# A change to a kernel

A Trainium2 kernel in raw Bass. Each change is traced through the code before it is run; then its result is given, and at the end why.

## The inputs

From the reference program:

~~~python
D_MODEL = 1024
BATCH = 1
SEQ = 512
DEPTH = 2
GRID_W = 64
CTX_LEN = 256
EPS = 1e-6
ATTN_Q_BLOCK = 128
NA_HEADS = 4
NA_HEAD_DIM = 64
NA_WIN_H = 8
NA_WIN_W = 16
NA_WIDTH = NA_HEADS * NA_HEAD_DIM
MLA_HEADS = 4
MLA_Q_RANK = 256
MLA_KV_RANK = 128
MLA_NOPE_DIM = 64
MLA_ROPE_DIM = 32
MLA_V_DIM = 64
MLA_WIDTH = MLA_HEADS * MLA_V_DIM
ROPE_THETA = 10000.0
GLA_HEADS = 4
GLA_DK = 64
GLA_DV = 128
GLA_KW = GLA_HEADS * GLA_DK
GLA_VW = GLA_HEADS * GLA_DV
GLA_GATE_RANK = 16
GLA_TAU = 16.0
GLA_CHUNK = 64
N_BRANCH = 3
N_EXPERTS = 16
EXPERT_FF = 1024
EC_CAPACITY = 2
IN_SIZES = (NA_WIDTH, NA_WIDTH, NA_WIDTH,
            MLA_Q_RANK, MLA_KV_RANK, MLA_ROPE_DIM,
            GLA_KW, GLA_KW, GLA_VW, GLA_GATE_RANK, GLA_GATE_RANK, GLA_VW,
            D_MODEL, D_MODEL, D_MODEL)
D_IN = sum(IN_SIZES)
kernel_name = 'hybrid_na_mla_gla_ec_diffusion_block'
_drawn_inputs = setup_inputs
def setup_inputs(seed: int = 0) -> dict:
    key = jax.random.key(seed)
    ks = iter(jax.random.split(key, 32))
    def nrm(shape, std):
        return jax.random.normal(next(ks), shape, jnp.float32) * std
    def gain(shape):
        return 1.0 + nrm(shape, 0.02)
    D = D_MODEL
    return {
        'x': nrm((BATCH, SEQ, D), 1.0),
        'c': nrm((BATCH, D), 1.0),
        'ctx': nrm((BATCH, CTX_LEN, D), 1.0),
        'c_ctx': nrm((D,), 1.0),
        'ada_w': nrm((DEPTH, D, 6 * D), 0.5 * D ** -0.5),
        'ada_b': nrm((DEPTH, 6 * D), 0.01),
        'norm1': gain((DEPTH, D)),
        'norm2': gain((DEPTH, D)),
        'w_in': nrm((DEPTH, D, D_IN), D ** -0.5),
        'na_rpb': nrm((DEPTH, NA_HEADS, 2 * NA_WIN_H - 1, 2 * NA_WIN_W - 1), 0.1),
        'mla_q_norm': gain((DEPTH, MLA_Q_RANK)),
        'mla_w_uq': nrm((DEPTH, MLA_Q_RANK, MLA_HEADS * (MLA_NOPE_DIM + MLA_ROPE_DIM)), MLA_Q_RANK ** -0.5),
        'mla_kv_norm': gain((DEPTH, MLA_KV_RANK)),
        'mla_w_ukv': nrm((DEPTH, MLA_KV_RANK, MLA_HEADS * (MLA_NOPE_DIM + MLA_V_DIM)), MLA_KV_RANK ** -0.5),
        'gla_w_af': nrm((DEPTH, GLA_GATE_RANK, GLA_KW), GLA_GATE_RANK ** -0.5),
        'gla_b_af': 1.0 + nrm((DEPTH, GLA_KW), 0.5),
        'gla_w_ab': nrm((DEPTH, GLA_GATE_RANK, GLA_KW), GLA_GATE_RANK ** -0.5),
        'gla_b_ab': 1.0 + nrm((DEPTH, GLA_KW), 0.5),
        'gla_o_norm': gain((DEPTH, GLA_DV)),
        'w_br_a': nrm((DEPTH, NA_WIDTH, D), NA_WIDTH ** -0.5),
        'w_br_b': nrm((DEPTH, MLA_WIDTH, D), MLA_WIDTH ** -0.5),
        'w_br_c': nrm((DEPTH, GLA_VW, D), GLA_VW ** -0.5),
        'w_out': nrm((DEPTH, D, D), D ** -0.5),
        'moe_router': nrm((DEPTH, D, N_EXPERTS), D ** -0.5),
        'moe_w_gate': nrm((DEPTH, N_EXPERTS, D, EXPERT_FF), D ** -0.5),
        'moe_w_up': nrm((DEPTH, N_EXPERTS, D, EXPERT_FF), D ** -0.5),
        'moe_w_down': nrm((DEPTH, N_EXPERTS, EXPERT_FF, D), EXPERT_FF ** -0.5),
        'final_norm': gain((D,)),
    }
def setup_inputs(seed=0):
    import zlib
    import numpy as np
    out = dict(_drawn_inputs(seed))
    spreads = {}
    factors = {'ada_b': 4.844,
     'norm1': 7.158,
     'norm2': 6.112,
     'na_rpb': 8.0,
     'mla_q_norm': 8.0,
     'mla_kv_norm': 8.0,
     'gla_o_norm': 8.0,
     'final_norm': 3.116}
    for name, (base, spread) in spreads.items():
        noise = np.random.default_rng([zlib.crc32(name.encode()), seed]).standard_normal(out[name].shape)
        drawn = base * np.exp(spread * noise) if base else spread * noise
        out[name] = __import__('jax').numpy.asarray(drawn.astype(out[name].dtype))
    for name, factor in factors.items():
        out[name] = (out[name] * factor).astype(out[name].dtype)
    return out
~~~

## The kernel

This version passes the check below. Parts that the changes do not touch are left out, as marked.

~~~python
from contextlib import ExitStack
import numpy as np
# ... lines 3 to 8 stand in the diff
P = 128
D = 1024
KD = D // P
SEQ, CTX = 512, 256
TOK = SEQ + CTX
NT = TOK // P
CT = CTX // P
# ... lines 16 to 24 left out
C = 64
NCH = TOK // C
RANK = 16
# ... lines 28 to 33 stand in the diff
O_NAQK, O_NAV, O_DQ, O_DKV = 0, 512, 768, 1024
O_GQK, O_GV, O_GA, O_OG, O_M = 1184, 1696, 2208, 2240, 2752
DMLA = QR + KVR + ROPE
K_ID, K_TRI, K_IOTA, K_WIN, K_COS, K_SIN, K_ONE = 0, 128, 384, 448, 512, 640, 768
K_ALL = 896
LAT, CX = slice(CTX, TOK), slice(0, CTX)
# ... lines 40 to 55 left out
        for half, pos in enumerate((tok // GRID_W, tok % GRID_W)):
# ... lines 57 to 63 left out
def hybrid_kernel(nc, a, out):
    ctx = ExitStack()
    with ctx:
        def sb(name, shape):
            return ctx.enter_context(nc.sbuf_tensor(name, shape, F32))
        def sem(name):
            return ctx.enter_context(nc.semaphore(name))
        def sems(name):
            return [sem(f"{name}{l}") for l in range(DEPTH)]
        KB = 256
        x_sb = sb("x_sb", [P, NT, D])
# ... lines 75 to 81 stand in the diff
        modT = sb("modT", [P, 48, 2])
        scl = sb("scl", [P, 2, KD, 2])
        router = sb("router", [P, KD, E])
        st = sb("st", [P, 64])
        stm = sb("stm", [P, 4, 8])
        mst = sb("mst", [P, 4, 12])
        top8 = sb("top8", [P, 2, 8])
        turn_s = sb("turn_s", [P, 2, NT, GE])
        hTf = hT[:, :, :].rearrange("p a b -> p (a b)")
        oTf = oT[:, :, :].rearrange("p a b -> p (a b)")
        ringf = ring[:, :, :].rearrange("p a b -> p (a b)")
        def carve(flat, kb, *dims):
            n = int(np.prod(dims))
            v = flat[:, int(kb * KB):int(kb * KB) + n]
            if len(dims) == 1:
                return v
            names = "abcd"[:len(dims)]
            return v.rearrange(f"p ({' '.join(names)}) -> p {' '.join(names)}",
                               **{c: d for c, d in zip(names, dims)})
        ar = arena[:, :]
        ident = cst[:, K_ID:K_ID + P]
# ... lines 103 to 105 left out
        ones = cst[:, K_ONE:K_ONE + P]
        xn1 = carve(ar, 0, NT, D)
        xn2 = carve(oTf, 0, NT, D)
# ... lines 109 to 141 left out
        qT, kT = carve(ar, 0, H, TOK), carve(ar, 32, H, TOK)
        mv = carve(ar, 12, NT, H, DH)
        prob = carve(ar, 78, 2, TOK)
        probT = carve(ar, 84, 2, NT, P)
        o_tok = carve(ar, 90, NT, 256)
        yT = carve(ar, 0, KD, TOK)
        w_br = carve(ar, 24, KD, D)
# ... lines 149 to 163 stand in the diff
        selT_l, selT_c = carve(ringf, 21, 2, SEQ), carve(ringf, 25, CTX)
        gate5 = carve(ringf, 26, D)
        aff = sb("aff", [P, NT, E])
        slot = sb("slot", [P, NT, E])
        fin_row = carve(ar, 0, D)
        fin = carve(ar, 4, SEQ // P, D)
        ps = [ctx.enter_context(nc.psum_tensor(f"ps{i}", [P, 512], F32)) for i in range(8)]
        rpb_scratch = [nc.dram_tensor(f"rpb_scratch{l}", [H * 15, PADW], F32, kind="Internal").ap()
# ... lines 172 to 244 left out
        m_up, m_sig, m_ok = sem("m_up"), sem("m_sig"), sem("m_ok")
        diag_ok, grow_up, grow_ok = sem("diag_ok"), sem("grow_up"), sem("grow_ok")
        y_up, y_ok = sem("y_up"), sem("y_ok")
# ... lines 248 to 259 stand in the diff
        started = sem("started")
        NJ = [sum(len(v) for v in projections(l).values()) for l in range(DEPTH)]
        NSEG = [len(segments(l)) for l in range(DEPTH)]
        NQ = [len(q_tiles(l)) for l in range(DEPTH)]
        UNITS = [H * n for n in NQ]
        NORMS = [n for l in range(DEPTH) for n in (NT, NQ[l])] + [SEQ // P]
# ... lines 266 to 272 left out
        def tile(t):
            return slice(t * P, (t + 1) * P)
# ... lines 275 to 284 left out
        def before(name, l):
            if name in ATTENTION:
                return sum(ATTENTION[name](i // 2) for i in range(l))
            return sum(COUNTS[name](i) if callable(COUNTS[name]) else COUNTS[name] for i in range(l))
        ATTENTION = {n: lambda l: UNITS[l] for n in ("s_up", "s_max", "s_exp", "p_up", "p_dve", "o_up", "o_ok")}
        ATTENTION |= {"p_act": lambda l: H * (NT - CT), "oT_up": lambda l: NQ[l], "oT_ok": lambda l: NQ[l]}
        TURNS = E // GE
        COUNTS = {
# ... lines 293 to 295 left out
            "z_up": 8, "z_act": 8, "z_dve": 8, "sp_ok": 4, "g_scan": 4, "g_exp": 8, "ke_ok": 4, "ke_up": 8, "ke_tok_ok": 8,
            "kv_up": 2 * KV_STEPS, "state_ok": 2 * KV_STEPS, "go_copied": lambda l: 2 * NQ[l],
            "mla_n": NT, "mlaT_up": lambda l: 2 * NSEG[l] + 2, "mlaT_ok": lambda l: 2 * NSEG[l] + 2,
# ... lines 299 to 306 stand in the diff
                                  "mla_root", "lg_up", "aff_exp", "aff_sh", "aff_ok", "affT_up", "top_ok", "slot_up",
                                  "slot_ok")}
        COUNTS |= {n: lambda l: UNITS[l] for n in ("a_up", "a_ok", "go_up")}
        COUNTS |= {n: lambda l: NQ[l] for n in ("go_ok", "goT_up", "goT_ok", "og_silu", "go_ms", "go_root")}
        COUNTS |= {n: lambda l: 24 * NSEG[l] for n in ("m_up", "m_sig", "m_ok")}
# ... lines 312 to 314 left out
        def _(sp):
            sp.dma_start(cst[:, :], a["constants"]).then_inc(cst_in, 16)
            sp.dma_start(x_sb[:, 0:CT, :], a["ctx"][0].rearrange("(t p) d -> p t d", p=P)).then_inc(x_in, 16)
            sp.dma_start(x_sb[:, CT:NT, :], a["x"][0].rearrange("(t p) d -> p t d", p=P)).then_inc(x_in, 16)
            def slot_read(l, i):
                kind, what = ring_loads(l)[i]
                if kind == "ada":
                    sp.wait_ge(ada_used, 12 * l + i + 1)
                elif kind == "m":
                    sp.wait_ge(m_up, before("m_up", l) + 3 * NSEG[l] * (what + 1))
# ... lines 325 to 340 stand in the diff
                    if i >= 2:
                        slot_read(l, i - 2)
                    if l and i == 0:
                        sp.wait_ge(x_ok, before("x_ok", l - 1) + moe_done(l - 1))
# ... lines 345 to 353 left out
                sp.wait_ge(y_ok, before("y_ok", l) + 2 * NQ[l])
                expert_loads(l, 0, True)
                with sp.Fori(1, TURNS) as g:
                    expert_loads(l, g, False)
            sp.wait_ge(fin_ok, SEQ // P)
            sp.dma_start(out[0].rearrange("(t p) d -> p t d", p=P), fin).then_inc(stored, 16)
# ... lines 360 to 366 stand in the diff
                rows = ((R_AB, 48, a["ada_b"][l]), (R_N1, 8, a["norm1"][l]), (R_N2, 8, a["norm2"][l]), (R_C, 8, a["c"][0]),
                        (R_CC, 8, a["c_ctx"]), (R_QN, 2, a["mla_q_norm"][l]), (R_KVN, 1, a["mla_kv_norm"][l]),
                        (R_ON, 1, a["gla_o_norm"][l]), (R_BF, 2, a["gla_b_af"][l]), (R_BB, 2, a["gla_b_ab"][l]))
                for r, n, src in rows:
                    pool.dma_start(vecs[r:r + n, :], src.rearrange("(r c) -> r c", c=P)).then_inc(vec_in, 16)
# ... lines 372 to 380 left out
                for half in range(2):
                    for h in range(H):
                        src = bass.AP(rpb_scratch[l].tensor, (h * 15 + 1 - half) * PADW, [[1, 64], [PADW, 14], [1, 64]])
                        pool.dma_start(bias_raw[64 * half:64 * half + 64, h, :, :], src).then_inc(bias_in, 16)
# ... lines 385 to 393 left out
            pool.wait_ge(x_ok, before("x_ok", DEPTH - 1) + moe_done(DEPTH - 1))
            fn = a["final_norm"]
            pool.dma_start(fin_row, bass.AP(fn.tensor, fn.offset, [[0, P], [1, D]])).then_inc(fin_in, 16)
        @block.tensor
        def _(pe):
            mm, tr = nc.tensor.matmul, nc.tensor.transpose
# ... lines 400 to 403 left out
            def project(l, name):
                w = ring_entry(l, name, WIDTH[name])
                jobs = projections(l)[name]
                for i, (c0, width, kind, where, _, _) in enumerate(jobs):
# ... lines 408 to 410 left out
                    for k in range(KD):
                        if kind == "F":
                            size = where.stop - where.start
# ... lines 414 to 474 left out
            def chunk_states(l):
                pe.wait_ge(ke_tok_ok, before("ke_tok_ok", l) + 8)
                pe.wait_ge(z_dve, before("z_dve", l) + 8)
                for i in range(KV_STEPS):
                    for d in range(2):
                        c = order(d)[i]
                        t, r = c // 2, C * (c % 2)
                        bank = ps[4 + 2 * d + i % 2]
# ... lines 483 to 589 left out
            def latent_heads(l):
# ... lines 591 to 603 left out
                def up(t):
# ... lines 605 to 629 left out
            def merge(l):
                pe.wait_ge(wbr_in, before("wbr_in", l) + 48)
                q = 0
                for j in range(KD):
                    w = ring_entry(l, "m", 3 * P, j)
                    for seg in segments(l):
                        size = seg.stop - seg.start
                        for b, kts in enumerate(((0, 1), (2, 3), (4, 5, 6, 7))):
                            if q >= 4:
                                pe.wait_ge(m_ok, before("m_ok", l) + q - 3)
# ... lines 640 to 646 left out
                pe.wait_ge(m_ok, before("m_ok", l) + q)
                for n in range(4 * NSEG[l]):
# ... lines 649 to 651 left out
                    mm(ps[n % 2][:, :], ones, diag.rearrange("p a b -> p (a b)"), start=True, stop=True).then_inc(grow_up, 1)
                pe.wait_ge(wout_in, before("wout_in", l) + 16)
                q = 0
                for t in q_tiles(l):
                    for half in range(2):
                        if q >= 4:
                            pe.wait_ge(y_ok, before("y_ok", l) + q - 3)
# ... lines 659 to 663 left out
                pe.wait_ge(y_ok, before("y_ok", l) + q)
                pe.wait_ge(grow_ok, before("grow_ok", l) + 4 * NSEG[l])
            def route(l):
# ... lines 667 to 669 left out
                last.then_inc(lg_up, 1)
                pe.wait_ge(aff_ok, before("aff_ok", l) + 1)
                for t in q_tiles(l):
                    bank, at = (ps[1], t - CT) if t >= CT else (ps[2], t)
                    last = tr(bank[0:E, tile(at)], aff[:, t, :], ident)
                last.then_inc(affT_up, 1)
                pe.wait_ge(top_ok, before("top_ok", l) + 1)
                for t in q_tiles(l):
                    last = tr(ps[3][:, t * E:(t + 1) * E], slotT[0:E, tile(t)], ident[0:E, 0:E])
# ... lines 679 to 698 stand in the diff
                        for t in range(4):
                            last = tr(ps[6 + p][:, tile(t)], selw_l[:, t, 2 * p:2 * p + 2, :].rearrange("p a b -> p (a b)"), ident)
                        last.then_inc(selT_up, 1)
                    if has_ctx:
# ... lines 703 to 742 stand in the diff
                        for half in range(2):
                            if q >= 4:
                                pe.wait_ge(x_ok, before("x_ok", l) + g * nq + (q - 3))
                            cols = slice(512 * half, 512 * half + 512)
# ... lines 747 to 751 left out
                            last.then_inc(sc_up, 1)
# ... lines 753 to 775 left out
        def _(act):
            do = nc.scalar.activation
            own = [0]
            def link(ins):
                own[0] += 1
                ins.then_inc(act_own, 1)
                act.wait_ge(act_own, own[0])
            def copies(l, name):
                for i, (_, width, kind, where, dst, scale) in enumerate(projections(l)[name]):
                    n = first_job(l, name) + i
                    if n % 2 == 0:
                        act.wait_ge(proj_up, before("proj_up", l) + n + 1)
                        m, size = (width, where.stop - where.start) if kind == "F" else (P, width)
                        do(dst, ps[n % 4][0:m, 0:size], ACT.Copy, scale=scale).then_inc(proj_act, 1)
# ... lines 790 to 802 left out
            def attention(l, i):
# ... lines 804 to 806 left out
                def exps(u):
# ... lines 808 to 813 left out
                    if t >= CT:
                        src = s_bias[:, u % 2, :] if i == 0 else ps[2 * (u % 2)][:, :]
# ... lines 816 to 830 left out
            for l in range(DEPTH):
# ... lines 832 to 893 left out
                for f in range(3):
                    for seg in ((LAT, CX) if f == 2 else segments(l)):
                        act.wait_ge(mlaT_up, before("mlaT_up", l) + n + 1)
                        dst = dkvnT[:, seg] if f == 2 else dqnT[:, f, seg]
                        do(dst, ps[n % 4][:, 0:seg.stop - seg.start], ACT.Copy, scale=col(R_QN + f)).then_inc(mlaT_ok, 1)
                        n += 1
                q0 = q_tiles(l)[0]
                for t in range(NT):
# ... lines 902 to 910 left out
                    do(mv[:, t, :, :], kv[:, :, DH:128], ACT.Copy).then_inc(q_nope, 1)
# ... lines 912 to 917 left out
                for j in range(KD):
                    for seg in segments(l):
                        size = seg.stop - seg.start
                        for b in range(3):
                            act.wait_ge(m_up, before("m_up", l) + q + 1)
                            if q >= 2:
                                act.wait_ge(m_ok, before("m_ok", l) + q - 1)
                            do(sig[q % 2][:, 0:size], ps[2 * (q % 4)][:, 0:size], ACT.Sigmoid).then_inc(m_sig, 1)
                            q += 1
                n = 0
                for i in range(2):
                    for s in range(NSEG[l]):
                        for half in range(2):
                            act.wait_ge(grow_up, before("grow_up", l) + n + 1)
                            cols = slice(512 * half, 512 * half + 512)
                            if i == 0:
                                do(gate_row[:, s, cols], ps[n % 2][:, :], ACT.Copy).then_inc(grow_ok, 1)
                            else:
                                r = slice(0, CAPL) if s == 0 else slice(CAPL, CAPL + CAPC)
                                do(gate5[r, cols], ps[n % 2][r, :], ACT.Copy).then_inc(grow_ok, 1)
                            n += 1
                act.wait_ge(y_ok, before("y_ok", l) + 2 * NQ[l])
                squares(2 * l + 1, xn2)
                modulate(l, 1)
# ... lines 942 to 979 stand in the diff
        def _(dve):
            v = nc.vector
            own = [0]
            def link(ins):
                own[0] += 1
                ins.then_inc(dve_own, 1)
                dve.wait_ge(dve_own, own[0])
            def copies(l, name):
                for i, (_, width, kind, where, dst, scale) in enumerate(projections(l)[name]):
                    n = first_job(l, name) + i
                    if n % 2:
                        dve.wait_ge(proj_up, before("proj_up", l) + n + 1)
                        m, size = (width, where.stop - where.start) if kind == "F" else (P, width)
                        v.tensor_scalar(dst, ps[n % 4][0:m, 0:size], scale, None, ALU.mult).then_inc(proj_dve, 1)
            def root(s):
                t0 = NT - NORMS[s]
                dve.wait_ge(nrm_ss, sum(NORMS[:s + 1]))
                v.tensor_scalar(st[:, 8 + t0:8 + NT], st[:, t0:NT], 1.0 / D, EPS, ALU.mult, ALU.add).then_inc(nrm_ms, 1)
# ... lines 998 to 1000 left out
            def scaled(s, xn):
                for t in range(root(s), NT):
                    v.tensor_scalar(xn[:, t, :], x_sb[:, t, :], st[:, 24 + t:25 + t], None, ALU.mult).then_inc(xn_ok, 1)
            def modulate(l, i):
                s = 2 * l + i
                if CTX_NORMS[s]:
                    for k in range(KD):
                        dve.wait_ge(hc_up, KD * sum(CTX_NORMS[:s]) + k + 1)
                        v.tensor_scalar(hT[:, k, CX], ps[4 + k % 2][:, 0:CTX], scl[:, i, k, 1:2], modT[:, 24 * i + k, 1:2],
                                        ALU.mult, ALU.add).then_inc(h_ctx, 1)
# ... lines 1011 to 1065 left out
            for l in range(DEPTH):
# ... lines 1067 to 1113 left out
                for i in range(KV_STEPS):
                    for d in range(2):
                        c, nxt = order(d)[i], order(d)[i + 1]
# ... lines 1117 to 1158 left out
                v.tensor_scalar(mst[:, 1, 6:12], mst[:, 0, 6:12], 1.0 / QR, EPS, ALU.mult, ALU.add).then_inc(mla_ms, 1)
# ... lines 1160 to 1197 left out
                for j in range(KD):
                    for seg in segments(l):
                        size = seg.stop - seg.start
                        for b in range(3):
                            dve.wait_ge(m_sig, before("m_sig", l) + q + 1)
                            br = ps[2 * (q % 4) + 1][:, 0:size]
# ... lines 1204 to 1211 stand in the diff
                dve.wait_ge(m_ok, before("m_ok", l) + q)
                n = 0
                for i in range(2):
                    for s in range(NSEG[l]):
                        for half in range(2):
# ... lines 1217 to 1219 left out
                            v.tensor_tensor(diag, ident.unsqueeze(1).to_broadcast([P, 4, P]),
                                            modT[:, m0:m0 + 4, s:s + 1].to_broadcast([P, 4, P]), ALU.mult).then_inc(diag_ok, 1)
# ... lines 1222 to 1224 left out
                for t in q_tiles(l):
                    for half in range(2):
                        cols = slice(512 * half, 512 * half + 512)
# ... lines 1228 to 1235 stand in the diff
                modulate(l, 1)
                dve.wait_ge(lg_up, before("lg_up", l) + 1)
                nt = NT - q0
                lg = ps[0][:, q0 * E:NT * E].rearrange("p (t e) -> p t e", e=E)
                link(v.tensor_reduce(st[:, 48 + q0:48 + NT], lg, AX_X, ALU.max))
                v.tensor_tensor(aff[:, q0:NT, :], lg, st[:, 48 + q0:48 + NT].unsqueeze(2).to_broadcast([P, nt, E]), ALU.subtract
# ... lines 1242 to 1245 left out
                v.tensor_tensor(aff[:, q0:NT, :], aff[:, q0:NT, :], st[:, 56 + q0:56 + NT].unsqueeze(2).to_broadcast([P, nt, E]),
                                ALU.mult).then_inc(aff_ok, 1)
# ... lines 1248 to 1256 left out
                cols = slice(q0 * P, TOK)
                link(v.tensor_scalar(chosen[0:E, cols], work[0:E, cols], 0.0, None, ALU.is_lt))
                for seg in segs:
                    last = v.tensor_tensor_scan(slotT[0:E, seg], ones[0:E, 0:1].to_broadcast([E, seg.stop - seg.start]),
                                                chosen[0:E, seg], 0.0, ALU.mult, ALU.add)
                link(last)
                link(v.tensor_tensor(slotT[0:E, cols], slotT[0:E, cols], chosen[0:E, cols], ALU.mult))
                v.tensor_scalar(slotT[0:E, cols], slotT[0:E, cols], 1.0, None, ALU.subtract).then_inc(top_ok, 1)
                dve.wait_ge(slot_up, before("slot_up", l) + 1)
# ... lines 1266 to 1274 stand in the diff
                    for t in range(q0, NT):
                        dst, i, cap = (sel_l, t - CT, CAPL) if t >= CT else (sel_c, t, CAPC)
                        last = v.tensor_tensor(dst[:, i, :, :], iota[:, 0:cap].unsqueeze(1).to_broadcast([P, GE, cap]),
                                               turn_s[:, 0, t, :].unsqueeze(2).to_broadcast([P, GE, cap]), ALU.is_equal)
                    last.then_inc(turn_own, 1)
                    dve.wait_ge(turn_own, before("turn_own", l) + g * 3 + 3)
                    for t in range(q0, NT):
                        src, dst, i, cap = (sel_l, selw_l, t - CT, CAPL) if t >= CT else (sel_c, selw_c, t, CAPC)
# ... lines 1283 to 1322 stand in the diff
                            cols = slice(512 * half, 512 * half + 512)
                            dve.wait_ge(sc_up, before("sc_up", l) + g * nq + (q + 1))
                            v.tensor_tensor(x_sb[:, t, cols], x_sb[:, t, cols], ps[q % 4][:, :], ALU.add).then_inc(x_ok, 1)
# ... lines 1326 to 1346 left out
~~~

## The check

Each version is built for the chip and then run in the instruction-level simulator with its race detector on. The run must end, and the outputs must be finite and agree with the reference within bounds. A version can fail by a data race, a semaphore race, a deadlock, NaN or inf, wrong values, a read of memory that it has not written, or a refusal by the build. The simulator fills memory that was never written with NaN and refuses most reads of bytes that still belong to an earlier tile. The race detector takes semaphore waits and drains, with what follows from them, as order. Queue order serves between TensorE's matmuls and transposes, except in the row-tile case below; on another engine it does not order a compute instruction's write after an earlier compute instruction's read, whatever the distance. It also counts as data races, when nothing orders them, two engines on one PSUM bank and 32-partition quadrant, reads included; two matmuls from different row tiles of one tiling mode into one bank and quadrant; and two Pool instructions in which different Q7 cores both read or both write the same 16 partitions, the cores being counted from each operand's start partition. A wait on an engine's compute instruction covers its earlier compute instructions. Most reads of SBUF or PSUM bytes last written under another tensor's name are refused, padding included.

## Change 1, to the kernel above

~~~diff
--- before.py
+++ after.py
@@ -3,6 +3,7 @@
 import concourse.bass as bass
 from concourse import mybir
 F32 = mybir.dt.float32
+F32R = mybir.dt.float32r
 ALU = mybir.AluOpType
 ACT = mybir.ActivationFunctionType
 AX_X = mybir.AxisListType.X
@@ -28,6 +29,23 @@
 E = 16
 CAPL, CAPC = 2 * SEQ // E, 2 * CTX // E
 GE = 4
+ROWS = CAPL + CAPC
+GRAIN = 4
+SLOTS = 3
+def turn_loads():
+    gate_up = [[(j, m, half, part) for half in range(2) for m in ("gate", "up") for part in range(2)] for j in range(GE)]
+    down = [[(j, "down", half, part) for half in range(2) for part in range(2)] for j in range(GE)]
+    out = list(gate_up[0])
+    for j in range(GE):
+        out += (gate_up[j + 1] if j + 1 < GE else []) + down[j]
+    return out
+LOADS = turn_loads()
+PER_TURN = len(LOADS)
+def used(j, matrix, half):
+    return SLOTS + LOADS.index((j, matrix, half, 1)) + 1
+def turned_after(i):
+    j, rest = LOADS[i][0], LOADS[i][1:]
+    return j - 1 if j and rest == ("gate", 0, 0) else j + 1 if j == GE - 2 and rest == ("down", 1, 1) else None
 NEG = -1.0e30
 WIN = 31
 PADW = 2 * GRID_W - 1
@@ -75,7 +93,14 @@
         hT = sb("hT", [P, KD, TOK])
         oT = sb("oT", [P, KD, TOK])
         ring = sb("ring", [P, 2, 16 * KB])
-        arena = sb("arena", [P, 96 * KB])
+        with nc.sbuf_tensor("arena", [P, 96 * KB], F32) as arena:
+            pass
+        def sbr(name, shape):
+            return ctx.enter_context(nc.sbuf_tensor(name, shape, F32R))
+        w_hi, w_lo = sbr("w_hi", [P, SLOTS, GRAIN, 512]), sbr("w_lo", [P, SLOTS, GRAIN, 512])
+        xg_hi, xg_lo = sbr("xg_hi", [P, KD, GE, ROWS]), sbr("xg_lo", [P, KD, GE, ROWS])
+        hidT_hi, hidT_lo = sbr("hidT_hi", [P, KD, ROWS]), sbr("hidT_lo", [P, KD, ROWS])
+        rest = sb("rest", [P, 18 * KB])
         cst = sb("cst", [P, K_ALL])
         vT = sb("vT", [P, R_ALL])
         silc = sb("silc", [P, 2, KD])
@@ -149,15 +174,14 @@
         w_out = carve(ar, 56, KD, D)
         gate_row = carve(ar, 88, 2, D)
         sig = [carve(ringf, 12, SEQ), carve(ringf, 14, SEQ)]
-        part = carve(ringf, 30, SEQ)
+        branch = carve(ringf, 30, SEQ)
         diag = carve(ringf, 30, 4, P)
-        ex = [carve(ar, 16 * i, KD, 512) for i in range(6)]
+        w_in_slot = [carve(ar, 78, GRAIN, 512), carve(ar, 86, GRAIN, 512), carve(hTf, 16, GRAIN, 512)]
         affT, work = carve(hTf, 0, TOK), carve(hTf, 3, TOK)
         chosen, slotT = carve(hTf, 6, TOK), carve(hTf, 9, TOK)
-        xg = carve(hTf, 0, KD, GE, CAPL + CAPC)
-        ye_l, ye_c = carve(hTf, 12, 2, D), carve(hTf, 20, D)
+        ye_l, ye_c = carve(hTf, 0, 2, D), carve(hTf, 8, D)
+        xg_sum = carve(hTf, 12, 2, GE * ROWS)
         hid = carve(ringf, 0, D)
-        hidT = carve(ringf, 4, KD, CAPL + CAPC)
         g_act = carve(ringf, 7, 2, 512)
         sel_l, selw_l = carve(ringf, 11, 4, GE, CAPL), carve(ringf, 15, 4, GE, CAPL)
         sel_c, selw_c = carve(ringf, 19, CT, GE, CAPC), carve(ringf, 20, CT, GE, CAPC)
@@ -248,12 +272,14 @@
         lg_up, aff_exp, aff_sh, aff_ok, affT_up, top_ok, slot_up, slot_ok = (
             sem("lg_up"), sem("aff_exp"), sem("aff_sh"), sem("aff_ok"), sem("affT_up"), sem("top_ok"),
             sem("slot_up"), sem("slot_ok"))
-        ex_in = [sem(f"ex_in{i}") for i in range(6)]
+        ex_in = [sem(f"ex_in{i}") for i in range(SLOTS)]
+        w_hi_ok, w_lo_ok, w_used = sem("w_hi_ok"), sem("w_lo_ok"), sem("w_used")
         sel_ok, selT_up, selT_ok = sem("sel_ok"), sem("selT_up"), sem("selT_ok")
-        xg_up, xg_act, xg_dve = sem("xg_up"), sem("xg_act"), sem("xg_dve")
-        gu_up, gu_silu, hid_ok = sem("gu_up"), sem("gu_silu"), sem("hid_ok")
+        xg_up, xg_sum_ok, xg_hi_ok, xg_lo_ok = sem("xg_up"), sem("xg_sum_ok"), sem("xg_hi_ok"), sem("xg_lo_ok")
+        xg_zero = sem("xg_zero")
+        gu_silu, hid_ok = sem("gu_silu"), sem("hid_ok")
         hidT_up, hidT_act, hidT_dve = sem("hidT_up"), sem("hidT_act"), sem("hidT_dve")
-        ye_up, ye_ok, sc_up, x_ok = sem("ye_up"), sem("ye_ok"), sem("sc_up"), sem("x_ok")
+        ye_ok, sc_up, x_ok = sem("ye_ok"), sem("sc_up"), sem("x_ok")
         fin_in, fin_ok, stored = sem("fin_in"), sem("fin_ok"), sem("stored")
         dve_own, act_own = sem("dve_own"), sem("act_own")
         turn_own = sem("turn_own")
@@ -299,8 +325,9 @@
             "qk_up": NT, "q_nope": NT, "qk_tok": NT, "qkT_up": NT, "qkT_act": lambda l: NQ[l], "qkT_dve": NT,
             "y_up": lambda l: 2 * NQ[l], "y_ok": lambda l: 2 * NQ[l],
             "sel_ok": TURNS, "selT_up": lambda l: TURNS * (1 + NSEG[l]), "selT_ok": lambda l: TURNS * (1 + NSEG[l]),
-            "xg_up": 8 * TURNS, "xg_act": 4 * TURNS, "xg_dve": 4 * TURNS, "gu_up": 4 * E, "gu_silu": 2 * E, "hid_ok": 2 * E,
-            "hidT_up": 2 * E, "hidT_act": E, "hidT_dve": E, "ye_up": 2 * E, "ye_ok": 2 * E, "turn_own": 3 * TURNS,
+            "xg_up": KD * TURNS, "xg_sum_ok": KD * TURNS, "xg_hi_ok": KD * TURNS, "xg_lo_ok": KD * TURNS,
+            "w_hi_ok": PER_TURN * TURNS, "w_lo_ok": PER_TURN * TURNS, "w_used": PER_TURN * TURNS,
+            "gu_silu": 2 * E, "hid_ok": 2 * E, "hidT_up": 2 * E, "hidT_act": 2 * E, "hidT_dve": 2 * E, "ye_ok": 2 * E, "turn_own": 3 * TURNS,
             "sc_up": lambda l: 2 * TURNS * NQ[l], "x_ok": lambda l: 2 * TURNS * NQ[l],
         }
         COUNTS |= {n: 1 for n in ("rpb_padded", "vecs_up", "vecs_ok", "silu_ok", "mod_ok", "mla_ss", "mla_ms",
@@ -325,16 +352,13 @@
                 else:
                     sp.wait_ge(proj_up, before("proj_up", l) + last_job(l, kind))
             def expert_loads(l, g, first):
-                for j in range(GE):
-                    for i, (name, half) in enumerate((("moe_w_gate", 0), ("moe_w_up", 0), ("moe_w_gate", 1),
-                                                      ("moe_w_up", 1), ("moe_w_down", 0), ("moe_w_down", 1))):
-                        if not first or j:
-                            if i < 4:
-                                sp.wait_ge(gu_up, g * (4 * GE) + (before("gu_up", l) + 4 * (j - 1) + i + 1))
-                            else:
-                                sp.wait_ge(ye_up, g * (2 * GE) + (before("ye_up", l) + 2 * (j - 1) + i - 3))
-                        src = a[name][l, bass.ds(g * GE + j, 1), :, 512 * half:512 * half + 512]
-                        sp.dma_start(ex[i], src.rearrange("e (k p) n -> p (e k) n", p=P)).then_inc(ex_in[i], 16)
+                for i, (j, matrix, half, part) in enumerate(LOADS):
+                    if not first or i >= SLOTS:
+                        sp.wait_ge(w_lo_ok, before("w_lo_ok", l) + g * PER_TURN + (i - SLOTS + 1))
+                    elif i == 2:
+                        sp.wait_ge(lg_up, l + 1)
+                    src = a["moe_w_" + matrix][l, bass.ds(g * GE + j, 1), part * 512:part * 512 + 512, 512 * half:512 * half + 512]
+                    sp.dma_start(w_in_slot[i % SLOTS], src.rearrange("e (k p) n -> p (e k) n", p=P)).then_inc(ex_in[i % SLOTS], 16)
             for l in range(DEPTH):
                 for i, (kind, what) in enumerate(ring_loads(l)):
                     n = l * RL + i
@@ -360,7 +384,8 @@
             sp.wait_ge(stored, 16)
         @block.gpsimd
         def _(pool):
-            nc.gpsimd.memset(mst[:, :, :], 1.0).then_inc(started, 1)
+            nc.gpsimd.memset(mst[:, 0:2, :], 1.0).then_inc(w_used, SLOTS)
+            nc.gpsimd.memset(mst[:, 2:4, :], 1.0).then_inc(started, 1)
             for l in range(DEPTH):
                 if l:
                     pool.wait_ge(x_ok, before("x_ok", l - 1) + moe_done(l - 1))
@@ -679,20 +704,36 @@
                 last.then_inc(slot_up, 1)
             def experts(l):
                 has_ctx = NSEG[l] - 1
-                rows = CAPL + CAPC * has_ctx
                 ns = 2 + has_ctx
                 nq = 2 * NQ[l]
-                with pe.Fori(0, E // GE) as g:
+                def product(g, i, bank, x_hi, x_lo, k0, part):
+                    pe.wait_ge(w_lo_ok, before("w_lo_ok", l) + g * PER_TURN + (i + 1))
+                    for k in range(GRAIN):
+                        for n, (x, w) in enumerate(((x_hi, w_hi), (x_lo, w_hi), (x_hi, w_lo))):
+                            last = mm(bank[0:ROWS, :], x(k0 + k), w[:, i % SLOTS, k, :], start=part == 0 and k == 0 and n == 0,
+                                      stop=part == 1 and k == GRAIN - 1 and n == 2)
+                    last.then_inc(w_used, 1)
+                def hidden_turned(g, j):
+                    pe.wait_ge(hid_ok, before("hid_ok", l) + g * 8 + (2 * j + 2))
+                    if j:
+                        pe.wait_ge(hidT_dve, before("hidT_dve", l) + g * 8 + 2 * j)
+                    for b in range(2):
+                        for k in range(4):
+                            last = tr(ps[4 + b][:, k * ROWS:(k + 1) * ROWS], hid[0:ROWS, tile(4 * b + k)], ident[0:ROWS, 0:ROWS])
+                        last.then_inc(hidT_up, 1)
+                if not has_ctx:
+                    pe.wait_ge(xg_zero, 2)
+                with pe.Fori(0, TURNS) as g:
                     pe.wait_ge(sel_ok, before("sel_ok", l) + g + 1)
                     for dt in range(KD):
                         if dt >= 2:
-                            pe.wait_ge((xg_act, xg_dve)[dt % 2], before("xg_act", l) + g * 4 + ((dt - 2) // 2 + 1))
+                            pe.wait_ge(xg_sum_ok, before("xg_sum_ok", l) + g * KD + (dt - 1))
                         bank = ps[4 + dt % 2]
                         for t in range(4):
                             last = mm(bank[:, 0:GE * CAPL], xn2[:, CT + t, tile(dt)], sel_l[:, t, :, :].rearrange("p a b -> p (a b)"),
                                       start=t == 0, stop=t == 3)
                         for t in range(CT * has_ctx):
-                            last = mm(bank[:, GE * CAPL:GE * (CAPL + CAPC)], xn2[:, t, tile(dt)],
+                            last = mm(bank[:, GE * CAPL:GE * ROWS], xn2[:, t, tile(dt)],
                                       sel_c[:, t, :, :].rearrange("p a b -> p (a b)"), start=t == 0, stop=t == CT - 1)
                         last.then_inc(xg_up, 1)
                     for p in range(2):
@@ -703,40 +744,24 @@
                         for t in range(CT):
                             last = tr(ps[0][:, tile(t)], selw_c[:, t, :, :].rearrange("p a b -> p (a b)"), ident)
                         last.then_inc(selT_up, 1)
-                    pe.wait_ge(xg_act, before("xg_act", l) + g * 4 + 4)
-                    pe.wait_ge(xg_dve, before("xg_dve", l) + g * 4 + 4)
+                    pe.wait_ge(xg_lo_ok, before("xg_lo_ok", l) + g * KD + KD)
                     pe.wait_ge(selT_ok, before("selT_ok", l) + g * ns + ns)
-                    def gate_up(j):
-                        for half in range(2):
-                            if j:
+                    for i, (j, matrix, half, part) in enumerate(LOADS):
+                        if matrix != "down":
+                            if j and matrix == "gate" and part == 0:
                                 pe.wait_ge(hid_ok, before("hid_ok", l) + g * 8 + (2 * (j - 1) + half + 1))
-                            for which in range(2):
-                                i = 2 * half + which
-                                pe.wait_ge(ex_in[i], g * (16 * GE) + 16 * (l * E + j + 1))
-                                for k in range(KD):
-                                    last = mm(ps[i][0:rows, :], xg[:, k, j, 0:rows], ex[i][:, k, :], start=k == 0, stop=k == KD - 1)
-                                last.then_inc(gu_up, 1)
-                    gate_up(0)
-                    for j in range(GE):
-                        if j + 1 < GE:
-                            gate_up(j + 1)
-                        pe.wait_ge(hid_ok, before("hid_ok", l) + g * 8 + (2 * j + 2))
-                        pe.nop(nofuse=True)
-                        for part_i in range(2):
-                            for k in range(4):
-                                last = tr(ps[4 + part_i][:, k * rows:(k + 1) * rows], hid[0:rows, tile(4 * part_i + k)],
-                                          ident[0:rows, 0:rows])
-                            last.then_inc(hidT_up, 1)
-                        pe.wait_ge(hidT_act, before("hidT_act", l) + g * 4 + (j + 1))
-                        pe.wait_ge(hidT_dve, before("hidT_dve", l) + g * 4 + (j + 1))
-                        for half in range(2):
-                            if j:
-                                pe.wait_ge(ye_ok, before("ye_ok", l) + g * 8 + (2 * (j - 1) + half + 1))
-                            pe.wait_ge(ex_in[4 + half], g * (16 * GE) + 16 * (l * E + j + 1))
-                            for k in range(KD):
-                                last = mm(ps[6 + half][0:rows, :], hidT[:, k, 0:rows], ex[4 + half][:, k, :],
-                                          start=k == 0, stop=k == KD - 1)
-                            last.then_inc(ye_up, 1)
+                            product(g, i, ps[2 * half + (matrix == "up")], lambda k: xg_hi[:, k, j, :], lambda k: xg_lo[:, k, j, :],
+                                    GRAIN * part, part)
+                            if turned_after(i) is not None:
+                                hidden_turned(g, turned_after(i))
+                            continue
+                        if half == 0 and part == 0:
+                            pe.wait_ge(hidT_dve, before("hidT_dve", l) + g * 8 + (2 * j + 2))
+                        if j and part == 0:
+                            pe.wait_ge(ye_ok, before("ye_ok", l) + g * 8 + (2 * (j - 1) + half + 1))
+                        product(g, i, ps[6 + half], lambda k: hidT_hi[:, k, :], lambda k: hidT_lo[:, k, :], GRAIN * part, part)
+                        if turned_after(i) is not None:
+                            hidden_turned(g, turned_after(i))
                     pe.wait_ge(ye_ok, before("ye_ok", l) + g * 8 + 8)
                     q = 0
                     for t in q_tiles(l):
@@ -942,38 +967,56 @@
                 act.wait_ge(aff_sh, before("aff_sh", l) + 1)
                 do(aff[:, q0:NT, :], aff[:, q0:NT, :], ACT.Exp).then_inc(aff_exp, 1)
                 has_ctx = NSEG[l] - 1
-                rows = CAPL + CAPC * has_ctx
                 ns = 2 + has_ctx
-                with act.Fori(0, E // GE) as g:
-                    for dt in range(0, KD, 2):
+                with act.Fori(0, TURNS) as g:
+                    def high(i):
+                        act.wait_ge(ex_in[i % SLOTS], 16 * TURNS * PER_TURN // SLOTS * l + g * (16 * PER_TURN // SLOTS)
+                                    + 16 * (i // SLOTS + 1))
+                        act.wait_ge(w_used, before("w_used", l) + g * PER_TURN + (i + 1))
+                        do(w_hi[:, i % SLOTS, :, :], w_in_slot[i % SLOTS], ACT.Copy).then_inc(w_hi_ok, 1)
+                    def silu(j, half):
+                        act.wait_ge(w_used, before("w_used", l) + g * PER_TURN + used(j, "gate", half))
+                        if j:
+                            act.wait_ge(hid_ok, before("hid_ok", l) + g * 8 + (2 * (j - 1) + half + 1))
+                        do(g_act[0:ROWS, half, :], ps[2 * half][0:ROWS, :], ACT.Silu).then_inc(gu_silu, 1)
+                    def hidden_high(j):
+                        if j:
+                            act.wait_ge(w_used, before("w_used", l) + g * PER_TURN + used(j - 1, "down", 1))
+                        for b in range(2):
+                            act.wait_ge(hidT_up, before("hidT_up", l) + g * 8 + (2 * j + b + 1))
+                            do(hidT_hi[:, 4 * b:4 * b + 4, :], ps[4 + b][:, 0:4 * ROWS].rearrange("p (a b) -> p a b", a=4), ACT.Copy
+                               ).then_inc(hidT_act, 1)
+                    for i in range(SLOTS):
+                        high(i)
+                    for dt in range(KD):
                         act.wait_ge(xg_up, before("xg_up", l) + g * KD + (dt + 1))
+                        if dt >= 2:
+                            act.wait_ge(xg_lo_ok, before("xg_lo_ok", l) + g * KD + (dt - 1))
                         for s in range(1 + has_ctx):
-                            c = slice(0, CAPL) if s == 0 else slice(CAPL, rows)
-                            b = slice(GE * c.start, GE * c.stop)
-                            last = do(xg[:, dt, :, c], ps[4][:, b].rearrange("p (a b) -> p a b", a=GE), ACT.Identity,
+                            c, n = ((0, CAPL), (CAPL, CAPC))[s]
+                            last = do(xg_sum[:, dt % 2, GE * c:GE * (c + n)], ps[4 + dt % 2][:, GE * c:GE * (c + n)], ACT.Identity,
                                       scale=scl[:, 1, dt, s:s + 1], bias=modT[:, 24 + dt, s:s + 1])
-                        last.then_inc(xg_act, 1)
+                        last.then_inc(xg_sum_ok, 1)
+                        act.wait_ge(xg_sum_ok, before("xg_sum_ok", l) + g * KD + (dt + 1))
+                        for s in range(1 + has_ctx):
+                            c, n = ((0, CAPL), (CAPL, CAPC))[s]
+                            last = do(xg_hi[:, dt, :, c:c + n], xg_sum[:, dt % 2, GE * c:GE * (c + n)].rearrange("p (a b) -> p a b", a=GE),
+                                      ACT.Copy)
+                        last.then_inc(xg_hi_ok, 1)
                     for p in range(2):
                         act.wait_ge(selT_up, before("selT_up", l) + g * ns + (p + 1))
                         do(selT_l[:, p, :], ps[6 + p][:, :], ACT.Copy).then_inc(selT_ok, 1)
                     if has_ctx:
                         act.wait_ge(selT_up, before("selT_up", l) + g * ns + 3)
                         do(selT_c, ps[0][:, 0:CTX], ACT.Copy).then_inc(selT_ok, 1)
-                    def silu(j):
-                        for half in range(2):
-                            act.wait_ge(gu_up, before("gu_up", l) + g * 16 + (4 * j + 2 * half + 1))
-                            if j:
-                                act.wait_ge(hid_ok, before("hid_ok", l) + g * 8 + (2 * (j - 1) + half + 1))
-                            do(g_act[0:rows, half, :], ps[2 * half][0:rows, :], ACT.Silu).then_inc(gu_silu, 1)
-                    silu(0)
-                    for j in range(GE):
-                        if j + 1 < GE:
-                            silu(j + 1)
-                        act.wait_ge(hidT_up, before("hidT_up", l) + g * 8 + (2 * j + 1))
-                        if j:
-                            act.wait_ge(ye_up, before("ye_up", l) + g * 8 + 2 * j)
-                        do(hidT[:, 0:4, 0:rows], ps[4][:, 0:4 * rows].rearrange("p (a b) -> p a b", a=4), ACT.Copy
-                           ).then_inc(hidT_act, 1)
+                    for i in range(SLOTS, PER_TURN + SLOTS):
+                        j, matrix, half, part = LOADS[i - SLOTS]
+                        if part == 1 and matrix == "gate":
+                            silu(j, half)
+                        if i < PER_TURN:
+                            high(i)
+                        if turned_after(i - SLOTS) is not None:
+                            hidden_high(turned_after(i - SLOTS))
             act.wait_ge(x_ok, before("x_ok", DEPTH - 1) + moe_done(DEPTH - 1))
             squares(2 * DEPTH, fin)
         @block.vector
@@ -1204,8 +1247,8 @@
                             if b == 0:
                                 v.tensor_tensor(yT[:, j, seg], sig[q % 2][:, 0:size], br, ALU.mult).then_inc(m_ok, 1)
                             else:
-                                link(v.tensor_tensor(part[:, 0:size], sig[q % 2][:, 0:size], br, ALU.mult))
-                                v.tensor_tensor(yT[:, j, seg], yT[:, j, seg], part[:, 0:size], ALU.add).then_inc(m_ok, 1)
+                                link(v.tensor_tensor(branch[:, 0:size], sig[q % 2][:, 0:size], br, ALU.mult))
+                                v.tensor_tensor(yT[:, j, seg], yT[:, j, seg], branch[:, 0:size], ALU.add).then_inc(m_ok, 1)
                                 if b == 1:
                                     dve.wait_ge(m_ok, before("m_ok", l) + q + 1)
                             q += 1
@@ -1228,8 +1271,8 @@
                         dve.wait_ge(y_up, before("y_up", l) + q + 1)
                         if q:
                             dve.wait_ge(y_ok, before("y_ok", l) + q)
-                        link(v.tensor_tensor(part, ps[2 + q % 4][:, :], gate_row[:, 0 if t >= CT else 1, cols], ALU.mult))
-                        v.tensor_tensor(x_sb[:, t, cols], x_sb[:, t, cols], part, ALU.add).then_inc(y_ok, 1)
+                        link(v.tensor_tensor(branch, ps[2 + q % 4][:, :], gate_row[:, 0 if t >= CT else 1, cols], ALU.mult))
+                        v.tensor_tensor(x_sb[:, t, cols], x_sb[:, t, cols], branch, ALU.add).then_inc(y_ok, 1)
                         q += 1
                 dve.wait_ge(y_ok, before("y_ok", l) + q)
                 scaled(2 * l + 1, xn2)
@@ -1266,9 +1309,40 @@
                 v.tensor_copy(slot[:, q0:NT, :], ps[3][:, q0 * E:NT * E].rearrange("p (t e) -> p t e", e=E)).then_inc(slot_ok, 1)
                 dve.wait_ge(slot_ok, before("slot_ok", l) + 1)
                 has_ctx = NSEG[l] - 1
-                rows = CAPL + CAPC * has_ctx
                 nq = 2 * NQ[l]
-                with dve.Fori(0, E // GE) as g:
+                if not has_ctx:
+                    for buf in (xg_hi, xg_lo):
+                        v.tensor_scalar(buf[:, :, :, CAPL:ROWS].rearrange("p a b c -> p (a b) c"),
+                                        ones[:, 0:CAPC].unsqueeze(1).to_broadcast([P, KD * GE, CAPC]), 0.0, None, ALU.mult
+                                        ).then_inc(xg_zero, 1)
+                with dve.Fori(0, TURNS) as g:
+                    def low(i):
+                        dve.wait_ge(w_hi_ok, before("w_hi_ok", l) + g * PER_TURN + (i + 1))
+                        dve.wait_ge(w_used, before("w_used", l) + g * PER_TURN + (i + 1))
+                        v.tensor_tensor(w_lo[:, i % SLOTS, :, :], w_in_slot[i % SLOTS], w_hi[:, i % SLOTS, :, :].bitcast(F32),
+                                        ALU.subtract).then_inc(w_lo_ok, 1)
+                    def hidden(j, half):
+                        dve.wait_ge(w_used, before("w_used", l) + g * PER_TURN + used(j, "up", half))
+                        dve.wait_ge(gu_silu, before("gu_silu", l) + g * 8 + (2 * j + half + 1))
+                        if j:
+                            dve.wait_ge(hidT_up, before("hidT_up", l) + g * 8 + 2 * j)
+                        v.tensor_tensor(hid[0:ROWS, 512 * half:512 * half + 512], g_act[0:ROWS, half, :],
+                                        ps[2 * half + 1][0:ROWS, :], ALU.mult).then_inc(hid_ok, 1)
+                    def hidden_low(j):
+                        if j:
+                            dve.wait_ge(w_used, before("w_used", l) + g * PER_TURN + used(j - 1, "down", 1))
+                        for b in range(2):
+                            dve.wait_ge(hidT_act, before("hidT_act", l) + g * 8 + (2 * j + b + 1))
+                            v.tensor_tensor(hidT_lo[:, 4 * b:4 * b + 4, :], ps[4 + b][:, 0:4 * ROWS].rearrange("p (a b) -> p a b", a=4),
+                                            hidT_hi[:, 4 * b:4 * b + 4, :].bitcast(F32), ALU.subtract).then_inc(hidT_dve, 1)
+                    def results(j, half):
+                        cols = slice(512 * half, 512 * half + 512)
+                        dve.wait_ge(w_used, before("w_used", l) + g * PER_TURN + used(j, "down", half))
+                        r = 64 * (j % 2)
+                        last = v.tensor_tensor(ye_l[r:r + 64, j // 2, cols], ps[6 + half][0:64, :], gate5[0:64, cols], ALU.mult)
+                        if has_ctx:
+                            last = v.tensor_tensor(ye_c[32 * j:32 * j + 32, cols], ps[6 + half][64:96, :], gate5[64:96, cols], ALU.mult)
+                        last.then_inc(ye_ok, 1)
                     v.tensor_copy(turn_s[:, 0, q0:NT, :], slot[:, q0:NT, bass.ds(g * GE, GE)]).then_inc(turn_own, 1)
                     v.tensor_copy(turn_s[:, 1, q0:NT, :], aff[:, q0:NT, bass.ds(g * GE, GE)]).then_inc(turn_own, 1)
                     dve.wait_ge(turn_own, before("turn_own", l) + g * 3 + 2)
@@ -1283,40 +1357,26 @@
                         last = v.tensor_tensor(dst[:, i, :, :], src[:, i, :, :],
                                                turn_s[:, 1, t, :].unsqueeze(2).to_broadcast([P, GE, cap]), ALU.mult)
                     last.then_inc(sel_ok, 1)
-                    for dt in range(1, KD, 2):
-                        dve.wait_ge(xg_up, before("xg_up", l) + g * KD + (dt + 1))
+                    for i in range(SLOTS):
+                        low(i)
+                    for dt in range(KD):
+                        dve.wait_ge(xg_hi_ok, before("xg_hi_ok", l) + g * KD + (dt + 1))
                         for s in range(1 + has_ctx):
-                            c = slice(0, CAPL) if s == 0 else slice(CAPL, rows)
-                            b = slice(GE * c.start, GE * c.stop)
-                            last = v.tensor_scalar(xg[:, dt, :, c], ps[5][:, b].rearrange("p (a b) -> p a b", a=GE),
-                                                   scl[:, 1, dt, s:s + 1], modT[:, 24 + dt, s:s + 1], ALU.mult, ALU.add)
-                        last.then_inc(xg_dve, 1)
-                    def hidden(j):
-                        for half in range(2):
-                            dve.wait_ge(gu_up, before("gu_up", l) + g * 16 + (4 * j + 2 * half + 2))
-                            dve.wait_ge(gu_silu, before("gu_silu", l) + g * 8 + (2 * j + half + 1))
-                            if j:
-                                dve.wait_ge(hidT_up, before("hidT_up", l) + g * 8 + 2 * j)
-                            v.tensor_tensor(hid[0:rows, 512 * half:512 * half + 512], g_act[0:rows, half, :],
-                                            ps[2 * half + 1][0:rows, :], ALU.mult).then_inc(hid_ok, 1)
-                    hidden(0)
-                    for j in range(GE):
-                        dve.wait_ge(hidT_up, before("hidT_up", l) + g * 8 + (2 * j + 2))
-                        if j:
-                            dve.wait_ge(ye_up, before("ye_up", l) + g * 8 + 2 * j)
-                        v.tensor_copy(hidT[:, 4:8, 0:rows], ps[5][:, 0:4 * rows].rearrange("p (a b) -> p a b", a=4)
-                                      ).then_inc(hidT_dve, 1)
-                        if j + 1 < GE:
-                            hidden(j + 1)
-                        for half in range(2):
-                            cols = slice(512 * half, 512 * half + 512)
-                            dve.wait_ge(ye_up, before("ye_up", l) + g * 8 + (2 * j + half + 1))
-                            r = 64 * (j % 2)
-                            last = v.tensor_tensor(ye_l[r:r + 64, j // 2, cols], ps[6 + half][0:64, :], gate5[0:64, cols], ALU.mult)
-                            if has_ctx:
-                                last = v.tensor_tensor(ye_c[32 * j:32 * j + 32, cols], ps[6 + half][64:96, :], gate5[64:96, cols],
-                                                       ALU.mult)
-                            last.then_inc(ye_ok, 1)
+                            c, n = ((0, CAPL), (CAPL, CAPC))[s]
+                            last = v.tensor_tensor(xg_lo[:, dt, :, c:c + n],
+                                                   xg_sum[:, dt % 2, GE * c:GE * (c + n)].rearrange("p (a b) -> p a b", a=GE),
+                                                   xg_hi[:, dt, :, c:c + n].bitcast(F32), ALU.subtract)
+                        last.then_inc(xg_lo_ok, 1)
+                    for i in range(SLOTS, PER_TURN + SLOTS):
+                        j, matrix, half, part = LOADS[i - SLOTS]
+                        if part == 1 and matrix == "up":
+                            hidden(j, half)
+                        if part == 1 and matrix == "down":
+                            results(j, half)
+                        if i < PER_TURN:
+                            low(i)
+                        if turned_after(i - SLOTS) is not None:
+                            hidden_low(turned_after(i - SLOTS))
                     q = 0
                     for t in q_tiles(l):
                         for half in range(2):
~~~

### Trace

1. The hunks, in order.
- Header: F32R, ROWS = 96, GRAIN = 4, SLOTS = 3, LOADS, `used`, `turned_after`.
- Allocation: `arena` opened and closed; w_hi, w_lo, xg_hi, xg_lo, hidT_hi, hidT_lo and `rest` take its place.
- Carves: `part` becomes `branch`; w_in_slot, ye_l, ye_c and xg_sum are placed.
- Semaphores and COUNTS: gu_up, ye_up, xg_act, xg_dve go; w_hi_ok, w_lo_ok, w_used, xg_sum_ok, xg_hi_ok, xg_lo_ok, xg_zero come.
- SP: `expert_loads` moves 512x512 quarters into three slots.
- Pool: two memsets of mst, the first adding 3 to w_used.
- PE: `product`, `hidden_turned`, banks 0-7.
- ACT: `high`, `silu`, `hidden_high`, xg_sum/xg_hi.
- DVE: `branch` renames, xg zeroing, `low`, `hidden`, `hidden_low`, `results`, xg_lo.

2. Space. w_hi and w_lo hold 3*4*512 floats, 24 KiB each; xg_hi and xg_lo 8*4*96, 12 each; hidT 8*96, 3 each. The sum is 78, and `rest` adds 18: 96 KiB, exactly arena. Slots 0 and 1 sit at arena 78-86 and 86-94, inside `rest`, which nobody writes by name. Slot 2 is hTf 16-24, and hT is 24 KiB. ye_l is 0-8, ye_c 8-12, xg_sum 12-15. No live overlap.

3. Names. Are any bytes read under a name other than their writer's? w_hi, w_lo and hidT are written whole before each use. xg_hi and xg_lo columns 0:64 are written each turn. Columns 64:96 are written in layer 0 by the context part, but in layer 1 arena data (w_br, w_out) lies there. The `if not has_ctx` loop writes them from DVE, once per buffer, and PE has `pe.wait_ge(xg_zero, 2)`. Later layer 1 turns write only 0:64, so the zeros last. The old `ex` buffers already overwrote all 96 KiB of arena, so no arena value could live across experts before either.

4. Load order. LOADS is gu0 (0-7), gu1 (8-15), d0 (16-19), gu2 (20-27), d1 (28-31), gu3 (32-39), d2 (40-43), d3 (44-47). PER_TURN is 48, divisible by 3. `turned_after` gives 8→0, 20→1, 32→2, 43→3, so each j is turned once.

5. Slot reuse by SP. Load 3 waits w_lo_ok >= 1, load 0's split. In turn 1, load 0 waits 48 - 2 = 46, meaning index 45, slot 0. ACT has read the slot by then, since `low` waits w_hi_ok. Load 2 of the first turn waits `lg_up, l + 1`, after the router's reads of hT; slots 0 and 1 follow the y_ok wait, the last reads of w_out and gate_row. ex_in: 16 loads per turn and slot, 256 per turn, 1024 per layer; the ACT formula gives those numbers. No two DMAs on one ex_in are in flight together.

6. w_used. It starts at 3. `high(i)` and `low(i)` wait i+1: index 3 needs 4, product 0 done; index 47 needs 48, product 44 done. `used(0,"gate",0)` is 3+1+1 = 5, product 1 done. Layer 1 begins at 192 + 3, matching `before`. Could Pool's add and a PE add meet one wait in either order? PE's first add follows w_lo_ok >= 1, which follows a w_used wait >= 1 that only Pool can meet. So Pool's add always comes first. An add of 3 on a compute instruction is unusual: the Trainium skill's overview says compute semaphores move by 1, though the page on DMA speaks only of DMA completion multiples. Whether a build refuses 3 is not settled by printed lines; this remains a residual risk.

7. The split memset. `started` is now on the second half of mst; a wait on it covers the earlier memset. Both halves cover the same partitions on the same cores.

8. xg phase. PE waits xg_sum_ok dt-1 from dt = 2, so bank 4 is rewritten only after ACT read dt-2. ACT waits xg_lo_ok dt-1 before reusing xg_sum[dt%2]; that wait implies DVE and ACT have both read it. Between xg_sum and xg_hi ACT waits on its own xg_sum_ok. Bank 4 or 5 is read by ACT alone here. At dt = 7 the counts are 8, and PE waits xg_lo_ok 8 before products. In the next turn dt 0 and 1 follow PE's hidT_dve 8 and ye_ok 8 waits, so banks and xg reads are finished.

9. First trip of the products. Products 0,1 go to ps[0], 2,3 to ps[1], 4,5 to ps[2], 6,7 to ps[3]. `start` falls on part 0's first matmul only. At 8, PE waits hid_ok 1 before restarting ps[0]; hidden(0,0) came at step 3 after gu_silu, so ACT has read ps[0] too. Then the transposes wait hid_ok 2 and write ps[4] and ps[5], separate from the open group in ps[0]. The removed `pe.nop` carried no semaphore; the wait on hid_ok stays.

10. hidT. ACT reads ps[4+b] after hidT_up; DVE reads it only after hidT_act, so the two readers are not together in a bank. ACT b=1 uses ps[5] while DVE uses ps[4]. Rewriting hidT for j = 1 waits used(0,"down",1), product 19; the transpose comes after product 20. For j = 0 of a later turn, high(11) just before already needs product 8 of that turn. `hidden_low` has the same cover through low(11).

11. Deadlock? At step 8 ACT runs high(11), needing product 8, then hidden_high(0). DVE runs low(11), then hidden_low(0). PE needs hid_ok 2 from step 7 only. Middle trip, 28-32: down 1 waits hidT_dve 4 from step 20 and ye_ok 1 from step 17; product 32 waits hid_ok 5 from step 23. Last: after 43 the transposes need hid_ok 8 (step 39) and hidT_dve 6 (step 32); hidden_high(3) needs product 43. Products 44-47 need hidT_dve 8, issued at step 43 before any later wait. Next turn's high(0) needs product 45, whose splits are already out. The chain advances.

12. Remaining reuse. hid waits hidT_up 2j; g_act waits hid_ok for j-1, and across turns xg_up carries PE's hid_ok 8. ps[6], ps[7] wait ye_ok; for j = 0, selT_ok. ps[0] after the scatter: sel_ok of the next turn is a later DVE instruction than the x_ok adds.

13. Legality and values. Stationary is [128,96], moving [128,512], output 96 partitions of one bank. The cross terms are hi*hi, lo*hi, hi*lo, only lo*lo dropped. ROWS = 96 in layer 1 gives silu(0)*0 = 0. Row index GRAIN*part+k matches rows 512*part in the source. `branch` frees the name `part`, which becomes local in the DVE body. The zeroing view merges (a b) with strides 384 and 96, which is uniform. The Trainium skill does not say how VectorE rounds into float32r, but each low part is formed by subtracting the stored high part.

14. Weighing. No race, stall or unwritten read follows from the printed lines. The riskiest new access is the layer 1 read of xg_hi columns 64:96, closed by the xg_zero writes and `pe.wait_ge(xg_zero, 2)`. What is left is build acceptance of the closed arena, the float32r operands and the add of 3. The forecast is a pass.

Verdict before the run: it passes the check (chance of passing: 77 in 100).

### Result

The version passed the check.

## Why change 1 passed

A near version failed with a data race:

~~~text
RaceCondition: Single-core race (core 0)
WRITE(turn_s) without proper synchronization with prior op WRITE(turn_s) which is Pool instruction #6, but this WRITE is only synchronized with Pool instructions through #5.
Prior Instruction I-940 :  PL Memset out=[dt.float32@turn_s_set:[[48, 128], [1, 48]]] mode=Const constant=0  update:S[w_used]+=3
Current Instruction I-12044 : DVE TensorCopy out=[dt.float32@turn_s_set:[[48, 128], [1, 24]]] in=[dt.float32@slot_set:R[DVE_tmp_12049][[96, 128], [16, 6], [1, 4]]]  update:S[turn_own]++1
~~~

From that version to this one (the hunks that bear on the fault; 5 others are left out):

~~~diff
--- before.py
+++ after.py
@@ -382,6 +385,6 @@
         @block.gpsimd
         def _(pool):
-            nc.gpsimd.memset(mst[:, :, :], 1.0).then_inc(started, 1)
-            nc.gpsimd.memset(turn_s[:, :, :, :], 0.0).then_inc(w_used, SLOTS)
+            nc.gpsimd.memset(mst[:, 0:2, :], 1.0).then_inc(w_used, SLOTS)
+            nc.gpsimd.memset(mst[:, 2:4, :], 1.0).then_inc(started, 1)
             for l in range(DEPTH):
                 if l:
~~~

It could most easily have broken in Pool's seeding of `w_used`. The three credits come from a memset, and the bytes it writes are written again by ACT and DVE long before either waits on `w_used`. Here the seed is `memset(mst[:, 0:2, :], 1.0).then_inc(w_used, SLOTS)`, followed by `memset(mst[:, 2:4, :], 1.0).then_inc(started, 1)`. A wait on `started` therefore covers the earlier seed too; this is the check's rule that a wait on an engine's compute instruction covers its earlier compute instructions.

The near version put the seed after `started`, on `turn_s`. The message names that memset, `update:S[w_used]+=3`, as Pool instruction #6, with DVE synchronized only through #5, likely the `started` memset. The DVE instruction is the copy `v.tensor_copy(turn_s[:, 0, q0:NT, :], ...)`. In the printed DVE loop it comes before `low(0)`, the first place in the turn that waits on `w_used`, so two writes of `turn_s` had no order. This version drops the `turn_s` memset.

The near version also differs in 5 hunks that are not printed here, and its message names none of their lines. In this version the waits of the hidden transposes are met in order: index 8 needs `hid_ok` 2 from step 7, and index 43 needs `hid_ok` 8 from step 39.

The trace in hindsight. The forecast was right. Step 7 decided the point that the near run exposes: "a wait on it covers the earlier memset". It rests on waits for `started` that stand in left-out lines, which the step did not say. Step 14 ranked the `xg_zero` read as riskiest instead; that access is also closed by its printed wait. The recount agrees: 48 loads, 16 per slot and turn, `ex_in` 256 per turn and 1024 per layer, `w_used` 192 + 3 at layer 1, turns at 8, 20, 32 and 43. The pass settles the doubts of steps 6, 13 and 14 for build and simulator: the add of 3, the float32r operands and the closed arena are accepted. On a chip: not run.

To carry over. When a semaphore is given starting credits by a memset, find the next access to the bytes it writes, and check that a wait before that access covers the memset, either on that semaphore or on a later compute instruction or drain of the same engine.
